# A change to a kernel

A Trainium2 kernel in raw Bass. Each change is traced through the code before it is run; then its result is given, and at the end why.

## The inputs

From the reference program:

~~~python
D_MODEL = 1024
BATCH = 1
SEQ = 512
DEPTH = 2
DEC_BATCH = 8
DEC_SEQ = 4
PAST_LEN = 2048
PAGE_SIZE = 128
SSM_GROUP = 16
N_GROUPS = D_MODEL // SSM_GROUP
SSM_STATE = 64
HEAD_DIM = 64
N_HEADS = D_MODEL // HEAD_DIM
N_KV_HEADS = 4
Q_PER_KV = N_HEADS // N_KV_HEADS
WINDOW = 128
NUM_BUCKETS = 32
MAX_DISTANCE = 128
D_FF = ((8 * D_MODEL // 3 + 127) // 128) * 128
CONV_WIDTH = 3
PLE_DIM = 256
N_A_LAYERS = DEPTH // 2
N_B_LAYERS = DEPTH - N_A_LAYERS
EPS = 1e-6
kernel_name = 'yoco_s5_swa_sink_convffn_step'
~~~

The reference program's inputs, by name, type and shape:

~~~text
x_prompt: float32 [1, 512, 1024]
x_sample: float32 [8, 4, 1024]
state_ssm_re: float32 [1, 8, 64, 64]
state_ssm_im: float32 [1, 8, 64, 64]
state_ffn_conv: float32 [2, 8, 2, 5632]
cache_k_win: float32 [8, 128, 4, 64]
cache_v_win: float32 [8, 128, 4, 64]
p_prompt: float32 [2, 1, 512, 256]
p_sample: float32 [2, 8, 4, 256]
g_mix: float32 [2, 1024]
g_ffn: float32 [2, 1024]
g_ple: float32 [2, 1024]
ssm_lam_re: float32 [1, 64, 64]
ssm_lam_im: float32 [1, 64, 64]
ssm_log_dt: float32 [1, 64]
ssm_b_re: float32 [1, 64, 64, 16]
ssm_b_im: float32 [1, 64, 64, 16]
ssm_c_re: float32 [1, 64, 16, 64]
ssm_c_im: float32 [1, 64, 16, 64]
ssm_d: float32 [1, 1024]
w_glu: float32 [1, 1024, 2048]
b_glu: float32 [1, 2048]
g_kv: float32 [1024]
w_k: float32 [1024, 256]
w_v: float32 [1024, 256]
k_norm: float32 [64]
w_q: float32 [1, 1024, 1024]
q_norm: float32 [1, 64]
sinks: float32 [1, 16]
w_o: float32 [1, 1024, 1024]
rel_bias: float32 [32, 16]
w_up: float32 [2, 1024, 5632]
conv_w: float32 [2, 3, 5632]
conv_b: float32 [2, 5632]
w_down: float32 [2, 2816, 1024]
w_ple_in: float32 [2, 256, 1024]
w_ple_gate: float32 [2, 1024, 1024]
~~~

## The kernel

This version passes the check below. Parts that the changes do not touch are left out, as marked.

~~~python
import math
from contextlib import ExitStack
import numpy as np
import concourse.bass as bass
from concourse import mybir
F32 = mybir.dt.float32
F32R = mybir.dt.float32r
I32 = mybir.dt.int32
ALU = mybir.AluOpType
ACT = mybir.ActivationFunctionType
AX_X = mybir.AxisListType.X
P = 128
D = 1024
KC = D // P
SEQ = 512
NSEQ = 8
STEPS = 4
NTOK = SEQ + NSEQ * STEPS
HT = NTOK // 2
HP = SEQ // 2
# ... lines 21 to 28 left out
FF = 2816
FC = FF // P
EXT = 2 + SEQ + NSEQ * (2 + STEPS)
CONV = EXT - 2
WKW = EXT + 4
TAIL0 = SEQ
KVH = 4
# ... lines 36 to 40 left out
PLE = 256
# ... lines 42 to 50 left out
V_GMIX, V_GFFN, V_GPLE, V_GKV, V_D, V_BGLU, V_KN, V_QN, V_N = 0, 16, 32, 48, 56, 64, 80, 81, 82
# ... lines 52 to 70 left out
    for row in range(P):
# ... lines 72 to 77 left out
        self.eng, self.sem, self.base, self.k, self.i, self.per = eng, sem, 0, 0, None, 0
    def link(self, ins):
        self.k += 1
        ins.then_inc(self.sem, 1)
        at = self.base + self.k
        self.eng.wait_ge(self.sem, at if self.i is None else self.i * self.per + at)
    def enter(self, i, per):
        self.base += self.k
        self.k, self.i, self.per = 0, i, per
# ... lines 87 to 90 left out
def build(nc, x_prompt, x_sample, state_ssm_re, state_ssm_im, state_ffn_conv, cache_k_win, cache_v_win,
# ... lines 92 to 96 left out
    with ExitStack() as ctx:
        sems = {}
        def shared(name):
            stage, _, what = name.partition("_")
            if stage in ("n0", "n1", "n2", "n3", "n4", "n5", "n6", "xq") and what:
# ... lines 102 to 107 left out
                return "norm_" + what, KC * ("n1", "n2", "n3", "xq", "n4", "n5").index(stage)
            if stage in ("up0", "up1"):
# ... lines 110 to 116 stand in the diff
            name, _ = shared(name)
            if name not in sems:
                sems[name] = ctx.enter_context(nc.semaphore(name))
            return sems[name]
        def before(name):
            return shared(name)[1]
        base = (nc.sbuf_base + 31) // 32 * 32
        room = (nc.sbuf_usable_end - base) // 32 * 32
        ctx.enter_context(nc.sbuf_tensor("arena", [P, room // 4 - 8], F32))
# ... lines 126 to 133 left out
        perm = Region(base)
        H = perm("H", [P, KC, NTOK])
        n_at = perm.at
        NH = perm("NH", [P, KC, NTOK], F32R)
        nl_at = perm.at
        NL = perm("NL", [P, KC, NTOK], F32R)
        RAW = perm("RAW", [P, 2, SLOT, P])
        SPL = perm("SPL", [P, 2, 2, SLOT, P], F32R)
        WK = perm("WK", [P, 4, WKW])
        RSTD = perm("RSTD", [P, NTOK])
# ... lines 144 to 146 left out
        VEC = perm("VEC", [P, V_N])
        CP = perm("CP", [P, 2, 4, FC * 2])
# ... lines 149 to 157 stand in the diff
        ph1 = Region(perm.at)
        EROT = ph1("EROT", [P, 2, PAIRS, NBLK])
# ... lines 160 to 167 left out
        PBD = ph1("PBD", [P, FQ, 2, 4, 32])
# ... lines 169 to 191 left out
        ff = Region(perm.at)
        AH = ff("AH", [P, FC, NTOK], F32R)
# ... lines 194 to 201 stand in the diff
        yst = Region(perm.at)
        YS = yst("YS", [P, 2, D])
        HSMP = yst("HSMP", [P, KC, 32])
        FSO = nc.alloc_sbuf_tensor_at("FSO", [PAIRS, 2, P], F32, offset=xs_at)
        VSO = nc.alloc_sbuf_tensor_at("VSO", [P, 2, 2, P], F32, offset=xs_at + 1024)
        PST = nc.alloc_sbuf_tensor_at("PST", [P, 5, PLE], F32, offset=fst.at + 32)
        at = Region(perm.at)
        QN = at("QN", [P, KC, NTOK])
        KN = at("KN", [P, 2, NTOK])
        VT = at("VT", [P, 2, NTOK])
# ... lines 212 to 225 left out
        VTS = at("VTS", [P, 2, 32])
        SM = at("SM", [P, 2, 6, 4])
        ux = Region(at.at)
        XQH = ux("XQH", [P, KC, NTOK], F32R)
        XQL = ux("XQL", [P, KC, NTOK], F32R)
# ... lines 231 to 234 left out
        ACC = ctx.enter_context(nc.psum_tensor("ACC", [P, 4, 512], F32))
        SS = ctx.enter_context(nc.psum_tensor("SS", [P, 2, 512], F32))
        MI = ctx.enter_context(nc.psum_tensor("MI", [P, 2, 512], F32))
        def acc(u):
            return ACC[:, 2 * u:2 * u + 2, 0:HT]
        def halves(row):
            return row.rearrange("p (h t) -> p h t", h=2)
        order = [("glu", 16), ("up0", 44), ("down0", 16), ("ple0", 8), ("kv", 4), ("q", 8), ("wo", 8),
                 ("up1", 44), ("down1", 16), ("ple1", 8)]
        first, at_ = {}, 0
# ... lines 245 to 247 left out
        def strip_of(name, n):
# ... lines 249 to 254 stand in the diff
            with nc.allow_non_contiguous_dma(reason="64 small elements"):
# ... lines 256 to 290 left out
                def turn(i, free):
                    for u in range(2):
                        if free:
                            sp.wait_ge(sem("split_done"), i * 2 + (strip_of(name, u) - 1))
                        todo = parts(i, u)
                        for dst, src in todo:
                            sp.dma_start(dst, src).then_inc(LOAD[u], 64 // len(todo))
# ... lines 298 to 392 left out
                    pool.wait_ge(sem("strip_done"), n - 1)
# ... lines 394 to 406 left out
        def _(pe):
            mm = nc.tensor.matmul
            tr = nc.tensor.transpose
            def turn(out, in_, rows):
                return tr(out, in_, IDN[0:rows, 0:rows])
# ... lines 412 to 442 left out
            def sumsq(name, m, start=False, stop=False):
                pe.wait_ge(sem(name + "_sq"), m + 1 + before(name + "_sq"))
                for h in range(2):
                    last = mm(SS[:, h, 0:HT], ONES[:], SQ[:, HT * h:HT * h + HT], start=start, stop=stop)
                last.then_inc(sem(name + "_summed"), 1)
# ... lines 448 to 516 left out
            def product(u, out, kt, k0, xh, xl, start, stop, w0=0, ready=None):
                for k in range(kt):
                    if ready:
                        pe.wait_ge(sem(ready), k0 + k + 1 + before(ready))
                    for n, (w, x) in enumerate(((0, xh), (0, xl), (1, xh))):
                        for h in range(2):
                            last = mm(out[:, h, :], SPL[:, u, w, w0 + k, :], x[:, k0 + k, HT * h:HT * h + HT],
                                      start=start and k == 0 and n == 0, stop=stop and k == kt - 1 and n == 2)
# ... lines 525 to 532 stand in the diff
                    product(u, acc(u), KC, 0, NH, NL, True, True, ready=ready if u == 0 else None).then_inc(sem("strip_done"), 1)
            pe.wait_ge(sem("v_taken"), KC)
            glu(0, ready="z_split", free=False)
# ... lines 536 to 564 stand in the diff
                        if free:
                            pe.wait_ge(sem(name + ("_gate", "_val")[u]), i + before(name + ("_gate", "_val")[u]))
# ... lines 567 to 573 stand in the diff
                name, norm, upn = "down%d" % l, "n%d" % (2 + 3 * l), "up%d" % l
                def one(i, v, first=False, start=False):
                    for u in range(2):
                        pe.wait_ge(sem("split_done"), i * 4 + (strip_of(name, 2 * v + u) + 1))
                        if u == 0 and not start:
                            pe.wait_ge(sem(norm + "_h"), i * 2 + (v - 1) + before(norm + "_h"))
                        last = product(u, acc(v), SLOT, SLOT * u, AH, AL, u == 0, u == 1,
                                       ready=upn + "_low" if first else None)
                        last.then_inc(sem("strip_done"), 1)
                pe.wait_ge(sem(upn + "_gate"), FC + before(upn + "_gate"))
                one(0, 0, True, True)
                pe.wait_ge(sem(upn + "_val"), FC + before(upn + "_val"))
                one(0, 1, False, True)
                sumsq(norm, 0, start=True)
                with pe.Fori(1, KC // 2) as i:
                    one(i, 0)
# ... lines 590 to 596 stand in the diff
                    for c in range(4):
                        last = turn(MI[0:18, g % 2, P * c:P * c + P], CT[:, 4 * g + c, :], P)
                    last.then_inc(sem("ct_made%d" % l), 1)
            def ple(l):
                name, norm = "ple%d" % l, "n%d" % (3 + 3 * l)
                def one(i, u, ready=None, start=False):
                    strip(name, i, u)
                    if not start:
# ... lines 605 to 614 stand in the diff
                    sumsq(norm, 0, start=True)
                with pe.Fori(1, KC // 2) as i:
                    one(i, 0)
                    if l == 0:
                        sumsq(norm, i * 2 - 1)
# ... lines 620 to 627 stand in the diff
            pe.wait_ge(sem("rb_dma"), 32)
# ... lines 629 to 636 left out
            for s in range(4):
                pe.wait_ge(sem("split_done"), strip_of("kv", s) + 1)
                if s >= 2:
# ... lines 640 to 645 stand in the diff
                pe.wait_ge(sem("split_done"), strip_of("q", s) + 1)
                pe.wait_ge(sem("kvq_taken"), s + 3)
                product(s % 2, acc(s % 2), KC, 0, XQH, XQL, True, True,
                        ready="xq_split" if s == 0 else None).then_inc(sem("strip_done"), 1)
# ... lines 650 to 653 left out
            pe.wait_ge(sem("head_done"), 2)
# ... lines 655 to 706 left out
            pe.wait_ge(sem("head_done"), KC + 2)
            pe.wait_ge(sem("kvq_taken"), 12)
# ... lines 709 to 765 left out
            def wo(i, u, start=False):
                strip("wo", i, u)
                if not start:
                    pe.wait_ge(sem("n4_h"), i * 2 + (u - 1) + before("n4_h"))
                product(u, acc(u), KC, 0, NH, NL, True, True).then_inc(sem("strip_done"), 1)
            pe.wait_ge(sem("att_taken"), NG + 1)
            pe.wait_ge(sem("att_max"), 4 * (NG + 1))
# ... lines 773 to 784 stand in the diff
            pe.wait_ge(sem("n6_h"), KC + before("n6_h"))
# ... lines 786 to 797 left out
        def _(act):
            chain = Chain(act, sem("act_chain"))
            A = nc.scalar.activation
            def copy(out, in_, **kw):
                return A(out, in_, ACT.Copy, **kw)
            def store(dst, src):
                act.dma_start(dst, src).then_inc(sem("out"), 16)
                outs[0] += 16
            def square(name, m, src, first=False, count=None):
                act.wait_ge(sem(name + "_h"), m + 1 + before(name + "_h"))
                if not first:
                    act.wait_ge(sem(name + "_summed"), m + before(name + "_summed"))
                A(SQ, src, ACT.Square).then_inc(sem(name + "_sq"), 1)
# ... lines 811 to 821 stand in the diff
            for m in range(KC):
                act.wait_ge(sem("x_made"), m + 1)
                copy(halves(H[:, m, :])[:, :, 0:HP], MI[:, m % 2, :].rearrange("p (h t) -> p h t", h=2)).then_inc(sem("x_turned"), 1)
            act.wait_ge(sem("x_made"), KC + 1)
            copy(H[:].rearrange("p m (h t) -> p m h t", h=2)[:, :, :, HP:HT],
                 ACC[:, 0, 0:256].rearrange("p (m h t) -> p m h t", m=KC, h=2)).then_inc(sem("x_turned"), 1)
# ... lines 828 to 862 left out
            def gelu(f):
                act.wait_ge(sem("y_taken"), f + 1)
                if f:
                    act.wait_ge(sem("z_split"), f)
                A(ZT, YT, ACT.Gelu_apprx_tanh).then_inc(sem("gelu_done"), 1)
                act.wait_ge(sem("gelu_done"), f + 1)
                copy(NH[:, f, :], ZT).then_inc(sem("z_high"), 1)
            for f in range(KC):
# ... lines 871 to 898 left out
                last.then_inc(sem("h0_placed"), 1)
# ... lines 900 to 906 stand in the diff
            copy(VSO[:].rearrange("p r h n -> p (r h n)"), MI[:, 0, :]).then_inc(sem("fs_out"), 1)
# ... lines 908 to 919 left out
            def gate(i):
                act.wait_ge(sem("strip_done"), i * 2 + 2)
                act.wait_ge(sem("glu_taken0"), i)
                A(halves(SG), acc(1), ACT.Sigmoid, bias=VEC[:, bass.ds(i + (V_BGLU + KC), 1)]).then_inc(sem("glu_taken1"), 1)
            act.wait_ge(sem("strip_done"), 2)
            act.wait_ge(sem("z_split"), KC)
# ... lines 926 to 971 stand in the diff
                act.wait_ge(sem("ct_done%d" % l), FC // 2 + before("ct_done%d" % l))
                store(conv_p[l, 0], CTO[0:2, :])
                store(conv_s[l].rearrange("b k n -> (b k) n"), CTO[2:18, :])
# ... lines 975 to 987 stand in the diff
# ... lines 988 to 990 left out
                with act.Fori(1, KC // 2) as i:
                    for u in range(2):
                        one(i * 2 + u)
                        sig(i * 2 + u, u)
# ... lines 995 to 1000 stand in the diff
# ... lines 1001 to 1009 left out
# ... lines 1010 to 1016 stand in the diff
# ... lines 1017 to 1019 left out
# ... lines 1020 to 1026 stand in the diff
                    act.wait_ge(sem("head_summed"), n)
                A(SQ, src, ACT.Square).then_inc(sem("head_sq"), 1)
            def head_root(n):
                act.wait_ge(sem("head_summed"), n + 1)
                if n:
# ... lines 1032 to 1051 stand in the diff
                    if n >= 1:
# ... lines 1053 to 1114 left out
            last.then_inc(sem("att_high"), 1)
# ... lines 1116 to 1122 stand in the diff
            act.wait_ge(sem("out"), outs[0])
            for b in range(5):
# ... lines 1125 to 1131 left out
                dst = y_prompt[0, P * b:P * b + P, :] if b < 4 else y_sample.rearrange("b t d -> (b t) d")
# ... lines 1133 to 1136 left out
        def _(dve):
# ... lines 1138 to 1140 left out
            TS = nc.vector.tensor_scalar
            cp = nc.vector.tensor_copy
            def STT(out, in0, scalar, in1, op0, op1):
                return nc.vector.scalar_tensor_tensor(out=out, in0=in0, scalar=scalar, in1=in1, op0=op0, op1=op1)
            M_, A_, S_ = ALU.mult, ALU.add, ALU.subtract
# ... lines 1146 to 1310 left out
            def skip(f):
                dve.wait_ge(sem("y_made"), f + 1)
                if f:
# ... lines 1314 to 1325 stand in the diff
                link(T(tv[0], H0[:, 0], a4[r], M_))
# ... lines 1327 to 1329 left out
                if r:
# ... lines 1331 to 1386 stand in the diff
                        link(STT(C, E[:, 1:1 + CONV], col(2), C, M_, A_))
                        STT(C, E[:, 0:CONV], col(1), C, M_, A_).then_inc(sem(name + ("_cg", "_cv")[u]), 1)
                    dve.wait_ge(sem(name + "_silu"), i + 1 + before(name + "_silu"))
                    dve.wait_ge(sem(name + "_cv"), i + 1 + before(name + "_cv"))
# ... lines 1391 to 1394 left out
                    T(halves(TT[:])[:, :, HP:HT].rearrange("p h (b t) -> p h b t", t=STEPS), smp(2), smp(3), M_).then_inc(sem(name + "_prod"), 1)
                    dve.wait_ge(sem(name + "_high"), i + 1 + before(name + "_high"))
                    T(AL[:, i, :], TT[:], AH[:, i, :].bitcast(F32), S_).then_inc(sem(name + "_low"), 1)
                    dve.wait_ge(sem(name + "_low"), i + 1 + before(name + "_low"))
                with dve.Fori(0, FC) as i:
# ... lines 1400 to 1439 stand in the diff
            dve.wait_ge(sem("snk_in"), 32)
# ... lines 1441 to 1461 left out
            def scale(g, w0, w):
# ... lines 1463 to 1469 left out
            def rest(g):
                kv, n = g // 4, g % 4
                rows = slice(HD * (kv % 2), HD * (kv % 2) + HD)
                tok = HT * (n // 2) + P * (n % 2)
                dve.wait_ge(sem("att_high"), g + 1)
                T(NL[rows, 4 * (kv // 2):4 * (kv // 2) + 4, tok:tok + P], SS[rows, g % 2, :].rearrange("p (r t) -> p r t", r=4),
                  NH[rows, 4 * (kv // 2):4 * (kv // 2) + 4, tok:tok + P].bitcast(F32), S_).then_inc(sem("att_taken"), 1)
# ... lines 1477 to 1488 left out
            for kv in range(KVH):
                rows = slice(HD * (kv % 2), HD * (kv % 2) + HD)
                for h in range(2):
                    dst = (slice(4 * (kv // 2), 4 * (kv // 2) + 4), slice(HT * h + HP, HT * h + HT))
                    last = T(NL[rows, dst[0], dst[1]].rearrange("p r (b t) -> p r b t", t=STEPS),
                             SS[rows, 0, P * kv + 64 * h:P * kv + 64 * h + 64].rearrange("p (b r t) -> p r b t", b=4, r=4),
                             NH[rows, dst[0], dst[1]].bitcast(F32).rearrange("p r (b t) -> p r b t", t=STEPS), S_)
# ... lines 1496 to 1502 stand in the diff
               H[:].rearrange("p m (h t) -> p m h t", h=2)[:, :, :, HP:HT]).then_inc(sem("hsmp"), 1)
# ... lines 1504 to 1525 left out
~~~

## The check

Each version is built for the chip and then run in the instruction-level simulator with its race detector on. The run must end, and the outputs must be finite and agree with the reference within bounds. A version can fail by a data race, a semaphore race, a deadlock, NaN or inf, wrong values, a read of memory that it has not written, or a refusal by the build. The simulator fills memory that was never written with NaN and refuses most reads of bytes that still belong to an earlier tile.

## Change 1, to the kernel above

~~~diff
--- before.py
+++ after.py
@@ -110,7 +110,7 @@
                 return "up_" + what, FC * int(stage[2])
             if stage in ("ple0", "ple1"):
                 return "ple_" + what, KC * int(stage[3])
-            if name[:-1] in ("cst_in", "ct_done", "ct_made", "cs_turned", "cs_done", "p_made", "p_high", "p_done"):
+            if name[:-1] in ("cst_in", "ct_done", "ct_made", "cs_turned", "cs_done", "p_made", "p_high", "p_done", "cs_low"):
                 return name[:-1], {"cst_in": 48, "ct_done": FC // 2, "ct_made": FC // 2}.get(name[:-1], 1) * int(name[-1])
             return name, 0
         def sem(name):
@@ -149,9 +149,9 @@
         EPSB = perm("EPSB", [P, 1])
         TIC2 = perm("TIC2", [P, 1])
         TIC = perm("TIC", [P, 1])
-        TT = RSTD
         SQ = WK[:, 0, 0:NTOK]
-        NT = [WK[:, 1, 0:NTOK], WK[:, 2, 0:NTOK]]
+        NEW = WK[:, 1, 0:NTOK]
+        GATE = WK[:, 2, 0:NTOK]
         SG = WK[:, 3, 0:NTOK]
         U = nc.alloc_sbuf_tensor_at("U", [P, KC, NTOK], F32, offset=n_at)
         PC = nc.alloc_sbuf_tensor_at("PC", [P, KC, NTOK], F32, offset=nl_at)
@@ -194,8 +194,9 @@
         AL = ff("AL", [P, FC, NTOK], F32R)
         PTH = ff("PTH", [P, 2, NTOK], F32R)
         PTL = ff("PTL", [P, 2, NTOK], F32R)
-        CSP = ff("CSP", [P, 2 * FC, 2 * NSEQ])
         CT = ff("CT", [P, 2 * FC, 18])
+        CSP = CT[:, :, 0:2 * NSEQ]
+        TT = ff("TT", [P, NTOK])
         fst = Region(perm.at)
         CST = fst("CST", [16, 2 * FF])
         CTO = nc.alloc_sbuf_tensor_at("CTO", [18, 2 * FF], F32, offset=perm.at)
@@ -249,6 +250,7 @@
             return n + first[name]
         block = ctx.enter_context(nc.Block())
         outs = [0]
+        outs_mid = [0]
         @block.sync
         def _(sp):
             LOAD = [sem("load0"), sem("load1")]
@@ -525,8 +527,10 @@
                 return last
             def strip(name, i, u, per=2):
                 pe.wait_ge(sem("split_done"), i * per + (strip_of(name, u) + 1))
-            def glu(i, ready=None, free=True):
+            def glu(i, ready=None, free=True, between=(None, None)):
                 for u in range(2):
+                    if between[u]:
+                        between[u](0)
                     strip("glu", i, u)
                     if free:
                         pe.wait_ge(sem("glu_taken%d" % u), i + before("glu_taken%d" % u))
@@ -536,29 +540,30 @@
             glu(1)
             pe.wait_ge(sem("y_taken"), KC)
             sumsq("n1", 0, start=True)
-            with pe.Fori(2, KC) as i:
+            with pe.Fori(2, KC - 1) as i:
                 glu(i)
                 sumsq("n1", i - 1)
-            sumsq("n1", KC - 1, stop=True)
-            def up(l):
+            def turn_past(l):
                 name = "up%d" % l
                 pe.wait_ge(sem("cst_in%d" % l), 48 + before("cst_in%d" % l))
                 if l == 0:
                     pe.wait_ge(sem("fs_out"), 1)
-                    pe.wait_ge(sem("glu_taken1"), KC)
-                    pe.wait_ge(sem("glu_taken0"), KC)
-                else:
-                    pe.wait_ge(sem("n4_h"), KC + before("n4_h"))
                 for c in range(2 * FC):
-                    last = turn(MI[:, c // FC, 16 * (c % FC):16 * (c % FC) + 16], CST[:, P * c:P * c + P], 16)
+                    turn(MI[:, c // FC, 16 * (c % FC):16 * (c % FC) + 16], CST[:, P * c:P * c + P], 16)
+                for c in range(2):
+                    last = turn(MI[:, c, 16 * FC:16 * FC + 32], PST[0:32, 4, P * c:P * c + P], 32)
                 last.then_inc(sem("cs_turned%d" % l), 1)
+            def turn_ple(l):
                 pe.wait_ge(sem("cs_done%d" % l), 1 + before("cs_done%d" % l))
+                pe.wait_ge(sem("cs_low%d" % l), 1 + before("cs_low%d" % l))
                 for c in range(2):
                     for b in range(4):
-                        turn(MI[:, c, P * b:P * b + P], PST[:, b, P * c:P * c + P], P)
-                for c in range(2):
-                    last = turn(ACC[:, 3, 32 * c:32 * c + 32], PST[0:32, 4, P * c:P * c + P], 32)
+                        last = turn(MI[:, c, P * b:P * b + P], PST[:, b, P * c:P * c + P], P)
                 last.then_inc(sem("p_made%d" % l), 1)
+            glu(KC - 1, between=(turn_past, turn_ple))
+            sumsq("n1", KC - 2)
+            def up(l):
+                name, norm = "up%d" % l, "n%d" % (1 + 3 * l)
                 def body(i, ready=None, free=True):
                     for u in range(2):
                         strip(name, i, u)
@@ -567,7 +572,10 @@
                         elif u == 1:
                             pe.wait_ge(sem("p_done%d" % l), 1 + before("p_done%d" % l))
                         product(u, acc(u), KC, 0, NH, NL, True, True, ready=ready if u == 0 else None).then_inc(sem("strip_done"), 1)
-                body(0, "n%d_split" % (1 + 3 * l), False)
+                        if not free and u == 0:
+                            sumsq(norm, KC - 1, stop=True)
+                pe.wait_ge(sem(norm + "_h"), KC + before(norm + "_h"))
+                body(0, norm + "_split", False)
                 with pe.Fori(1, FC) as i:
                     body(i)
             def down(l):
@@ -590,7 +598,6 @@
                     sumsq(norm, i * 2 - 1)
                     one(i, 1)
                     sumsq(norm, i * 2)
-                sumsq(norm, KC - 1, stop=True)
                 for g in range(FC // 2):
                     if g >= 2:
                         pe.wait_ge(sem("ct_done%d" % l), g - 1 + before("ct_done%d" % l))
@@ -605,10 +612,12 @@
                         pe.wait_ge(sem(norm + "_h"), i * 2 + (u - 1) + before(norm + "_h"))
                     product(u, acc(u), KC, 0, NH, NL, True, True, ready=ready)
                     if ready:
+                        sumsq("n%d" % (2 + 3 * l), KC - 1, stop=True)
                         pe.wait_ge(sem("ct_done%d" % l), FC // 2 + before("ct_done%d" % l))
                     else:
                         pe.wait_ge(sem(name + "_in"), i * 2 + u + before(name + "_in"))
                     product(u, MI[:, :, 0:HT], 2, 0, PTH, PTL, True, True, w0=KC).then_inc(sem("strip_done"), 1)
+                pe.wait_ge(sem("n%d_h" % (2 + 3 * l)), KC + before("n%d_h" % (2 + 3 * l)))
                 one(0, 0, "n%d_split" % (2 + 3 * l), True)
                 one(0, 1, None, True)
                 if l == 0:
@@ -620,8 +629,6 @@
                     one(i, 1)
                     if l == 0:
                         sumsq(norm, i * 2)
-                if l == 0:
-                    sumsq(norm, KC - 1, stop=True)
             up(0)
             down(0)
             ple(0)
@@ -640,6 +647,8 @@
                     pe.wait_ge(sem("kvq_taken"), s - 1)
                 product(s % 2, acc(s % 2), KC, 0, NH, NL, True, True,
                         ready="n3_split" if s == 0 else None).then_inc(sem("strip_done"), 1)
+                if s == 0:
+                    sumsq("n3", KC - 1, stop=True)
                 if s in (1, 2):
                     head_sums(s - 1)
             for s in range(KC):
@@ -773,12 +782,17 @@
             wo(0, 0, True)
             wo(0, 1, True)
             sumsq("n4", 0, start=True)
-            with pe.Fori(1, KC // 2) as i:
+            with pe.Fori(1, KC // 2 - 1) as i:
                 wo(i, 0)
                 sumsq("n4", i * 2 - 1)
                 wo(i, 1)
                 sumsq("n4", i * 2)
-            sumsq("n4", KC - 1, stop=True)
+            turn_past(1)
+            wo(KC // 2 - 1, 0)
+            sumsq("n4", KC - 3)
+            turn_ple(1)
+            wo(KC // 2 - 1, 1)
+            sumsq("n4", KC - 2)
             up(1)
             down(1)
             ple(1)
@@ -811,11 +825,10 @@
             def root(name):
                 act.wait_ge(sem(name + "_summed"), KC + before(name + "_summed"))
                 A(halves(RSTD[:]), SS[:, :, 0:HT], ACT.Sqrt, bias=EPSB[:], scale=1.0 / D).then_inc(sem(name + "_root"), 1)
-            def high(name, dst):
-                with act.Fori(0, KC // 2) as i:
-                    for u in range(2):
-                        act.wait_ge(sem(name + "_nt"), i * 2 + (u + 1) + before(name + "_nt"))
-                        copy(dst[:, i * 2 + u, :], NT[u]).then_inc(sem(name + "_high"), 1)
+            def high(name, of, g0, dst):
+                with act.Fori(0, KC) as i:
+                    act.wait_ge(sem(of + "_h"), i + 1 + before(of + "_h"))
+                    A(dst[:, i, :], H[:, i, :], ACT.Copy, scale=VEC[:, bass.ds(i + g0, 1)]).then_inc(sem(name + "_high"), 1)
             for r in range(2):
                 act.wait_ge(sem("c_made"), r + 1)
                 copy(CAC[:, 0, r].rearrange("p q c -> p (q c)"), ACC[:, 2 + r, :]).then_inc(sem("c_turned"), 1)
@@ -900,7 +913,9 @@
                 if f:
                     act.wait_ge(sem("y_made"), f)
                     expand_c(f, 1, 4, CBD[:], "cbd_ready")
-                    gelu(f - 1)
+                if f >= 2:
+                    gelu(f - 2)
+            gelu(KC - 2)
             gelu(KC - 1)
             act.wait_ge(sem("fs_turned"), 1)
             copy(FSO[:].rearrange("q r n -> q (r n)"), MI[0:PAIRS, 1, 0:256])
@@ -926,46 +941,44 @@
             A(halves(SG), acc(1), ACT.Sigmoid, bias=VEC[:, V_BGLU + KC:V_BGLU + KC + 1]).then_inc(sem("glu_taken1"), 1)
             gate(1)
             square("n1", 0, H[:, 0, :], True)
-            with act.Fori(2, KC) as i:
+            with act.Fori(2, KC - 1) as i:
                 gate(i)
                 square("n1", i - 1, H[:, i - 1, :])
+            def take_small(l):
+                act.wait_ge(sem("cs_turned%d" % l), 1 + before("cs_turned%d" % l))
+                for a in range(2):
+                    copy(CSP[:, FC * a:FC * a + FC, :], MI[:, a, 0:16 * FC].rearrange("p (c n) -> p c n", n=16))
+                copy(PTH[:].rearrange("p c (h t) -> p c h t", h=2)[:, :, :, HP:HT],
+                     MI[:, :, 16 * FC:16 * FC + 32].rearrange("p c (h t) -> p c h t", h=2)).then_inc(sem("cs_done%d" % l), 1)
+                act.wait_ge(sem("p_made%d" % l), 1 + before("p_made%d" % l))
+                for c in range(2):
+                    last = copy(halves(PTH[:, c, :])[:, :, 0:HP], MI[:, c, :].rearrange("p (h t) -> p h t", h=2))
+                last.then_inc(sem("p_high%d" % l), 1)
+            take_small(0)
+            square("n1", KC - 2, H[:, KC - 2, :])
+            gate(KC - 1)
+            high("n1", "n1", V_GFFN, NH)
             square("n1", KC - 1, H[:, KC - 1, :])
             def up(l):
                 name, n0, norm = "up%d" % l, first["up%d" % l], "n%d" % (1 + 3 * l)
-                act.wait_ge(sem("cs_turned%d" % l), 1 + before("cs_turned%d" % l))
-                for a in range(2):
-                    last = copy(CSP[:, FC * a:FC * a + FC, :].rearrange("p c n -> p (c n)"), MI[:, a, 0:16 * FC])
-                last.then_inc(sem("cs_done%d" % l), 1)
-                act.wait_ge(sem("p_made%d" % l), 1 + before("p_made%d" % l))
-                for c in range(2):
-                    copy(halves(PTH[:, c, :])[:, :, 0:HP], MI[:, c, :].rearrange("p (h t) -> p h t", h=2))
-                copy(PTH[:].rearrange("p c (h t) -> p c h t", h=2)[:, :, :, HP:HT],
-                     ACC[:, 3, 0:64].rearrange("p (c h t) -> p c h t", c=2, h=2)).then_inc(sem("p_high%d" % l), 1)
                 root(norm)
-                high(norm, NH)
-                def body(i, start=False):
-                    for u, what in enumerate(("_gate", "_val")):
-                        act.wait_ge(sem("strip_done"), i * 2 + (n0 + u + 1))
-                        if not start:
-                            act.wait_ge(sem(name + ("_cg", "_cv")[u]), i + before(name + ("_cg", "_cv")[u]))
-                        E = WK[:, u, :]
-                        copy(E[:, 2:2 + SEQ].rearrange("p (h t) -> p h t", h=2), acc(u)[:, :, 0:HP])
-                        copy(E[:, 2 + SEQ:EXT].rearrange("p (h b s) -> p h b s", h=2, s=6)[:, :, :, 2:6],
-                             acc(u)[:, :, HP:HT].rearrange("p h (b t) -> p h b t", t=STEPS)).then_inc(sem(name + what), 1)
+                def body(i):
                     act.wait_ge(sem(name + "_cg"), i + 1 + before(name + "_cg"))
                     A(WK[:, 2, 0:CONV], WK[:, 2, 0:CONV], ACT.Silu).then_inc(sem(name + "_silu"), 1)
                     act.wait_ge(sem(name + "_prod"), i + 1 + before(name + "_prod"))
                     copy(AH[:, i, :], TT[:]).then_inc(sem(name + "_high"), 1)
-                body(0, True)
-                with act.Fori(1, FC) as i:
+                with act.Fori(0, FC) as i:
                     body(i)
-            def chunk_squares(name):
-                square(name, 0, H[:, 0, :], True)
-                with act.Fori(1, KC) as i:
-                    square(name, i, H[:, i, :])
+            def chunk_squares(name, g0=None):
+                with act.Fori(0, KC) as i:
+                    act.wait_ge(sem(name + "_h"), i + 1 + before(name + "_h"))
+                    if g0 is not None:
+                        A(NH[:, i, :], H[:, i, :], ACT.Copy, scale=VEC[:, bass.ds(i + g0, 1)]).then_inc(sem(name + "_high"), 1)
+                    A(SQ, H[:, i, :], ACT.Square).then_inc(sem(name + "_sq"), 1)
+                    act.wait_ge(sem(name + "_summed"), i + 1 + before(name + "_summed"))
             def down(l):
                 norm = "n%d" % (2 + 3 * l)
-                chunk_squares(norm)
+                chunk_squares(norm, V_GPLE + KC * l)
                 for g in range(FC // 2):
                     act.wait_ge(sem("ct_made%d" % l), g + 1 + before("ct_made%d" % l))
                     copy(CTO[:, 512 * g:512 * g + 512], MI[0:18, g % 2, :]).then_inc(sem("ct_done%d" % l), 1)
@@ -975,13 +988,12 @@
             def ple(l):
                 name, norm, nxt, n0 = "ple%d" % l, "n%d" % (2 + 3 * l), "n%d" % (3 + 3 * l), first["ple%d" % l]
                 root(norm)
-                high(norm, NH)
                 def one(m, start=False):
-                    act.wait_ge(sem("strip_done"), m + (n0 + 1))
+                    act.wait_ge(sem(name + "_raw"), m + 1 + before(name + "_raw"))
                     if not start:
                         act.wait_ge(sem(name + "_in"), m + before(name + "_in"))
                 def sig(m, u):
-                    A(halves(SG), acc(u), ACT.Sigmoid).then_inc(sem(name + "_sig"), 1)
+                    A(SG, GATE, ACT.Sigmoid).then_inc(sem(name + "_sig"), 1)
                 one(0, True)
                 sig(0, 0)
                 one(1)
@@ -995,6 +1007,8 @@
                         if l == 0:
                             square(nxt, i * 2 + (u - 1), H[:, i * 2 + (u - 1), :])
                 if l == 0:
+                    act.wait_ge(sem("strip_done"), n0 + KC)
+                    high("n3", "n3", V_GKV, NH)
                     square(nxt, KC - 1, H[:, KC - 1, :])
             up(0)
             down(0)
@@ -1010,7 +1024,6 @@
             act.wait_ge(sem("rb_done"), 1)
             act.dma_start(bias_rows, RBR[:].unsqueeze(1).to_broadcast([16, P, BW])).then_inc(sem("rows_out"), 16)
             root("n3")
-            high("n3", NH)
             act.wait_ge(sem("rows_out"), 16)
             flat = bias_rows.rearrange("h a n -> h (a n)")
             def window(h0, h1, rows, cols):
@@ -1020,7 +1033,7 @@
             for b in range(NSEQ):
                 for k in range(KVH):
                     act.dma_start(SBT[16 * b:16 * b + 16, k, :], window(RQ * k, RQ * k + RQ, STEPS, WIN + STEPS)).then_inc(sem("sbt_in"), 16)
-            high("xq", XQH)
+            high("xq", "n3", V_GMIX + KC, XQH)
             def head_square(n):
                 src = KN[:, n, :] if n < 2 else QN[:, n - 2, :]
                 if n:
@@ -1032,20 +1045,8 @@
                     act.wait_ge(sem("head_done"), n)
                 A(halves(SG), SS[:, :, 0:HT], ACT.Sqrt, bias=EPSB[:], scale=1.0 / HD).then_inc(sem("head_root"), 1)
             for s in range(12):
-                act.wait_ge(sem("strip_done"), first["kv"] + s + 1)
                 if s == 0:
-                    act.wait_ge(sem("xq_split"), KC + before("xq_split"))
-                    act.wait_ge(sem("out"), outs[0])
-                a = acc(s % 2)
-                if s < 2:
-                    copy(KN[:, s, 0:SEQ].rearrange("p (h t) -> p h t", h=2), a[:, :, 0:HP])
-                    last = copy(KN[:, s, SEQ:NTOK].rearrange("p (h t) -> p h t", h=2), a[:, :, HP:HT])
-                elif s < 4:
-                    copy(halves(VT[:, s - 2, :]), a)
-                    last = copy(VTS[:, s - 2, :].rearrange("p (h t) -> p h t", h=2), a[:, :, HP:HT])
-                else:
-                    last = copy(halves(QN[:, s - 4, :]), a)
-                last.then_inc(sem("kvq_taken"), 1)
+                    outs_mid[0] = outs[0]
                 act.wait_ge(sem("kvq_taken"), s + 1)
                 n = s if s < 2 else s - 2
                 if s < 2 or s >= 4:
@@ -1116,7 +1117,15 @@
             act.wait_ge(sem("att_out"), NG + 1)
             act.wait_ge(sem("out"), outs[0])
             load_ffn(1)
-            chunk_squares("n4")
+            with act.Fori(0, KC - 2) as i:
+                act.wait_ge(sem("n4_h"), i + 1 + before("n4_h"))
+                A(SQ, H[:, i, :], ACT.Square).then_inc(sem("n4_sq"), 1)
+                act.wait_ge(sem("n4_summed"), i + 1 + before("n4_summed"))
+            take_small(1)
+            square("n4", KC - 2, H[:, KC - 2, :])
+            act.wait_ge(sem("strip_done"), first["up1"])
+            high("n4", "n4", V_GFFN + KC, NH)
+            square("n4", KC - 1, H[:, KC - 1, :])
             up(1)
             down(1)
             ple(1)
@@ -1314,12 +1323,15 @@
                     dve.wait_ge(sem("gelu_done"), f)
                 STT(YT.rearrange("p (c i) -> p i c", i=STEPS), U[:, f, :].rearrange("p (i c) -> p i c", i=STEPS),
                     VEC[:, V_D + f:V_D + f + 1], YV, M_, A_).then_inc(sem("y_taken"), 1)
+            def rest(f):
                 dve.wait_ge(sem("z_high"), f + 1)
                 T(NL[:, f, :], ZT, NH[:, f, :].bitcast(F32), S_).then_inc(sem("z_split"), 1)
             for f in range(KC):
                 scan(f)
                 if f:
                     skip(f - 1)
+                if f >= 2:
+                    rest(f - 2)
             a4 = [pr(j).unsqueeze(1).to_broadcast([P, NSEQ, PAIRS]) for j in (A4_RE, A4_IM)]
             tv = [V[:, j].rearrange("p q c -> p (q c)")[:, 0:NSEQ * PAIRS].rearrange("p (b q) -> p b q", b=NSEQ) for j in range(2)]
             for r in range(2):
@@ -1331,56 +1343,60 @@
                     last.then_inc(sem("fs_ready"), 1)
                 else:
                     link(last)
+            rest(KC - 2)
             skip(KC - 1)
-            with dve.Fori(0, KC) as i:
+            rest(KC - 1)
+            def glu(i):
                 dve.wait_ge(sem("strip_done"), i * 2 + 2)
                 dve.wait_ge(sem("glu_taken1"), i + 1)
-                STT(halves(NT[0]), acc(0), VEC[:, bass.ds(i + V_BGLU, 1)], halves(SG), A_, M_).then_inc(sem("glu_taken0"), 1)
+                bias = VEC[:, V_BGLU + i:V_BGLU + i + 1] if isinstance(i, int) else VEC[:, bass.ds(i + V_BGLU, 1)]
+                STT(halves(NEW), acc(0), bias, halves(SG), A_, M_).then_inc(sem("glu_taken0"), 1)
                 dve.wait_ge(sem("glu_taken0"), i + 1)
-                T(H[:, i, :], H[:, i, :], NT[0], A_).then_inc(sem("n1_h"), 1)
+                T(H[:, i, :], H[:, i, :], NEW, A_).then_inc(sem("n1_h"), 1)
                 dve.wait_ge(sem("n1_h"), i + 1 + before("n1_h"))
-            def normalize(name, g0, lo, hi, done):
-                def chunk(m, u, later=True):
-                    if later:
-                        dve.wait_ge(sem(done), m - 1 + before(done))
-                    STT(NT[u], H[:, m, :], VEC[:, bass.ds(m + g0, 1)] if later else VEC[:, g0 + m:g0 + m + 1], RSTD[:],
-                        M_, M_).then_inc(sem(name + "_nt"), 1)
-                def rest(m, u):
-                    dve.wait_ge(sem(name + "_high"), m + 1 + before(name + "_high"))
-                    T(lo[:, m, :], NT[u], hi[:, m, :].bitcast(F32), S_).then_inc(sem(done), 1)
-                chunk(0, 0, False)
-                chunk(1, 1, False)
-                rest(0, 0)
-                with dve.Fori(1, KC // 2) as i:
-                    chunk(i * 2, 0)
-                    rest(i * 2 - 1, 1)
-                    chunk(i * 2 + 1, 1)
-                    rest(i * 2, 0)
-                rest(KC - 1, 1)
+            def take_small(l):
+                dve.wait_ge(sem("cs_done%d" % l), 1 + before("cs_done%d" % l))
+                for c in range(2):
+                    last = T(halves(PTL[:, c, :])[:, :, HP:HT], MI[:, c, 16 * FC:16 * FC + 32].rearrange("p (h t) -> p h t", h=2),
+                             halves(PTH[:, c, :])[:, :, HP:HT].bitcast(F32), S_)
+                last.then_inc(sem("cs_low%d" % l), 1)
+                dve.wait_ge(sem("p_high%d" % l), 1 + before("p_high%d" % l))
+                for c in range(2):
+                    last = T(halves(PTL[:, c, :])[:, :, 0:HP], MI[:, c, :].rearrange("p (h t) -> p h t", h=2),
+                             halves(PTH[:, c, :])[:, :, 0:HP].bitcast(F32), S_)
+                last.then_inc(sem("p_done%d" % l), 1)
+            with dve.Fori(0, KC - 1) as i:
+                glu(i)
+            take_small(0)
+            glu(KC - 1)
+            def low(name, m, g0, hi, lo):
+                dve.wait_ge(sem(name + "_high"), m + 1 + before(name + "_high"))
+                STT(lo[:, m, :], H[:, m, :], VEC[:, bass.ds(m + g0, 1)], hi[:, m, :].bitcast(F32), M_, S_).then_inc(sem(name + "_split"), 1)
+            def lows(name, g0, hi, lo):
+                with dve.Fori(0, KC) as i:
+                    low(name, i, g0, hi, lo)
             def up(l):
                 name = "up%d" % l
-                dve.wait_ge(sem("p_high%d" % l), 1 + before("p_high%d" % l))
-                for c in range(2):
-                    T(halves(PTL[:, c, :])[:, :, 0:HP], MI[:, c, :].rearrange("p (h t) -> p h t", h=2),
-                      halves(PTH[:, c, :])[:, :, 0:HP].bitcast(F32), S_)
-                    last = T(halves(PTL[:, c, :])[:, :, HP:HT], ACC[:, 3, 32 * c:32 * c + 32].rearrange("p (h t) -> p h t", h=2),
-                             halves(PTH[:, c, :])[:, :, HP:HT].bitcast(F32), S_)
-                last.then_inc(sem("p_done%d" % l), 1)
                 norm = "n%d" % (1 + 3 * l)
+                lows(norm, V_GFFN + KC * l, NH, NL)
                 reciprocal_root(norm)
-                normalize(norm, V_GFFN + KC * l, NL, NH, norm + "_split")
-                dve.wait_ge(sem(norm + "_split"), KC + before(norm + "_split"))
                 for u in range(2):
                     link(nc.vector.memset(WK[:, u, 0:2], 0.0))
+                n0 = first[name]
                 def body(i, start=False):
                     for u, what in enumerate(("_gate", "_val")):
                         E, C = WK[:, u, :], WK[:, 2 + u, 0:CONV]
                         ch = i + FC * u
+                        dve.wait_ge(sem("strip_done"), i * 2 + (n0 + u + 1))
+                        T(E[:, 2:2 + SEQ].rearrange("p (h t) -> p h t", h=2), acc(u)[:, :, 0:HP], halves(RSTD[:])[:, :, 0:HP], M_)
+                        T(E[:, 2 + SEQ:EXT].rearrange("p (h b s) -> p h b s", h=2, s=6)[:, :, :, 2:6],
+                          acc(u)[:, :, HP:HT].rearrange("p h (b t) -> p h b t", t=STEPS),
+                          halves(RSTD[:])[:, :, HP:HT].rearrange("p h (b t) -> p h b t", t=STEPS), M_).then_inc(sem(name + what), 1)
                         dve.wait_ge(sem(name + what), i + 1 + before(name + what))
-                        link(cp(E[:, 2 + SEQ:EXT].rearrange("p (b s) -> p b s", s=6)[:, :, 0:2],
-                                CSP[:, ch, :].rearrange("p (b s) -> p b s", s=2)))
-                        cp(CT[:, ch, :].rearrange("p (j s) -> p j s", s=2),
-                           E[:, TAIL0:TAIL0 + 54].rearrange("p (j s) -> p j s", s=6)[:, :, 0:2])
+                        link(TS(E[:, 2 + SEQ:EXT].rearrange("p (b s) -> p b s", s=6)[:, :, 0:2],
+                                CSP[:, ch, :].rearrange("p (b s) -> p b s", s=2), 1.0, None, M_))
+                        TS(CT[:, ch, :].rearrange("p (j s) -> p j s", s=2),
+                           E[:, TAIL0:TAIL0 + 54].rearrange("p (j s) -> p j s", s=6)[:, :, 0:2], 1.0, None, M_)
                         def col(vec):
                             return CP[:, l, vec, bass.ds(ch, 1)] if not start else CP[:, l, vec, ch:ch + 1]
                         link(TS(C, E[:, 2:2 + CONV], col(3), col(0), M_, A_))
@@ -1400,40 +1416,62 @@
                     chain.enter(i, 6)
                     body(i)
                     chain.leave(FC)
-            def add_chunks(stage, norm, per):
+            def add_chunks(stage, norm, per, g0=None):
                 with dve.Fori(0, KC // 2) as i:
                     for u in range(2):
                         dve.wait_ge(sem("strip_done"), i * (2 * per) + (first[stage] + per * (u + 1)))
                         T(halves(H[:, i * 2 + u, :]), acc(u), halves(H[:, i * 2 + u, :]), A_).then_inc(sem(norm + "_h"), 1)
+                        if g0 is not None:
+                            dve.wait_ge(sem(norm + "_h"), i * 2 + (u + 1) + before(norm + "_h"))
+                            low(norm, i * 2 + u, g0, NH, NL)
             def ple(l):
                 name, norm, nxt = "ple%d" % l, "n%d" % (2 + 3 * l), "n%d" % (3 + 3 * l)
+                n0 = first[name]
                 reciprocal_root(norm)
-                normalize(norm, V_GPLE + KC * l, NL, NH, norm + "_split")
-                dve.wait_ge(sem(norm + "_split"), KC + before(norm + "_split"))
-                with dve.Fori(0, KC) as i:
-                    dve.wait_ge(sem(name + "_sig"), i + 1 + before(name + "_sig"))
-                    T(halves(NT[0]), MI[:, :, 0:HT], halves(SG), M_).then_inc(sem(name + "_in"), 1)
-                    dve.wait_ge(sem(name + "_in"), i + 1 + before(name + "_in"))
-                    T(H[:, i, :], H[:, i, :], NT[0], A_).then_inc(sem(nxt + "_h"), 1)
-                    dve.wait_ge(sem(nxt + "_h"), i + 1 + before(nxt + "_h"))
+                def one(i, u):
+                    m = i * 2 + u
+                    dve.wait_ge(sem("strip_done"), m + (n0 + 1))
+                    T(halves(GATE), acc(u), halves(RSTD[:]), M_).then_inc(sem(name + "_raw"), 1)
+                    dve.wait_ge(sem(name + "_sig"), m + 1 + before(name + "_sig"))
+                    T(halves(NEW), MI[:, :, 0:HT], halves(SG), M_).then_inc(sem(name + "_in"), 1)
+                    dve.wait_ge(sem(name + "_in"), m + 1 + before(name + "_in"))
+                    T(H[:, m, :], H[:, m, :], NEW, A_).then_inc(sem(nxt + "_h"), 1)
+                    dve.wait_ge(sem(nxt + "_h"), m + 1 + before(nxt + "_h"))
+                with dve.Fori(0, KC // 2) as i:
+                    one(i, 0)
+                    one(i, 1)
             up(0)
-            add_chunks("down0", "n2", 2)
+            add_chunks("down0", "n2", 2, V_GPLE)
             dve.wait_ge(sem("strip_done"), first["ple0"])
             nc.vector.memset(RB[NBUCK:NBUCK + 1, :], NEG).then_inc(sem("rb_mask"), 1)
             ple(0)
+            lows("n3", V_GKV, NH, NL)
             reciprocal_root("n3")
-            normalize("n3", V_GKV, NL, NH, "n3_split")
-            dve.wait_ge(sem("n3_split"), KC + before("n3_split"))
-            normalize("xq", V_GMIX + KC, XQL, XQH, "xq_split")
+            lows("xq", V_GMIX + KC, XQH, XQL)
             link(TS(VEC[:, V_QN:V_QN + 1], VEC[:, V_QN:V_QN + 1], HD ** -0.5, None, M_))
-            for n in range(10):
+            def head(n):
                 dve.wait_ge(sem("head_root"), n + 1)
                 link(nc.vector.reciprocal(SG, SG))
                 row, g = (KN[:, n, :], V_KN) if n < 2 else (QN[:, n - 2, :], V_QN)
-                if n < 2:
-                    STT(row, row, VEC[:, g:g + 1], SG, M_, M_).then_inc(sem("head_done"), 1)
+                STT(row, row, VEC[:, g:g + 1], SG, M_, M_).then_inc(sem("head_done"), 1)
+            for s in range(12):
+                dve.wait_ge(sem("strip_done"), first["kv"] + s + 1)
+                if s == 0:
+                    dve.wait_ge(sem("out"), outs_mid[0])
+                a, rs = acc(s % 2), halves(RSTD[:])
+                if s < 2:
+                    T(KN[:, s, 0:SEQ].rearrange("p (h t) -> p h t", h=2), a[:, :, 0:HP], rs[:, :, 0:HP], M_)
+                    last = T(KN[:, s, SEQ:NTOK].rearrange("p (h t) -> p h t", h=2), a[:, :, HP:HT], rs[:, :, HP:HT], M_)
+                elif s < 4:
+                    T(halves(VT[:, s - 2, :]), a, rs, M_)
+                    last = T(VTS[:, s - 2, :].rearrange("p (h t) -> p h t", h=2), a[:, :, HP:HT], rs[:, :, HP:HT], M_)
                 else:
-                    STT(row, row, VEC[:, g:g + 1], SG, M_, M_).then_inc(sem("head_done"), 1)
+                    last = T(halves(QN[:, s - 4, :]), a, rs, M_)
+                last.then_inc(sem("kvq_taken"), 1)
+                n = s if s < 2 else s - 2
+                if (s < 2 or s >= 4) and n >= 1:
+                    head(n - 1)
+            head(9)
             NG = 16
             dve.wait_ge(sem("bias_in"), 16)
             dve.wait_ge(sem("sbt_in"), 16 * NSEQ * KVH)
@@ -1496,7 +1534,7 @@
             last.then_inc(sem("att_taken"), 1)
             add_chunks("wo", "n4", 1)
             up(1)
-            add_chunks("down1", "n5", 2)
+            add_chunks("down1", "n5", 2, V_GPLE + KC)
             ple(1)
             dve.wait_ge(sem("out"), outs[0])
             cp(HSMP[:].rearrange("p m (h t) -> p m h t", h=2),
~~~

### Trace

1. Hunks in order.
- `shared`: `cs_low` gets per-layer offset 1.
- Layout: `NT` becomes `NEW` (WK 1) and `GATE` (WK 2). `CSP` becomes a view of `CT`. `TT` leaves `RSTD` for its own bytes in `ff`.
- `outs_mid`: a Python cell.
- PE: `turn_past`/`turn_ple` move into glu strip 7 and into wo. The last `sumsq` of n1 to n4 moves behind the first product of the following stage.
- ACT: `high` scales `H` directly, `gelu` lags one more f, `take_small` is added, and `chunk_squares` also writes `NH` and waits on `_summed` inside its loop.
- DVE: `rest` lags, `take_small`, `low`/`lows`, RSTD applied on PSUM results in up, ple and kv/q, and `kvq_taken` moves to DVE.

2. Names. `ple0_raw` maps to `ple_raw` with offset 8l. `cs_low1` maps to `cs_low` with offset 1. `xq_high` waits on `n3_h`, which exists. Each has one producing engine. Closed.

3. Layout in bytes from `perm.at`. AH and AL take 2 x 47872 = 95744, and PTH and PTL take 2 x 4352, giving 104448. Before: CSP 2816, then CT 3168, end 110432. After: CT 3168 ends at 107616, and TT 2176 ends at 109792. The total shrinks and stays inside the old range.
Does the `CT` tail write destroy history still needed? For channel ch, the CSP read is `link(TS(E..., CSP[:, ch, :]...))`, and the link waits before `TS(CT[:, ch, :]...)` writes. Other channels have other rows. Closed by the link.

4. gelu pipeline. At f=2 DVE runs scan(2), then skip(1) (`y_made` 2, `gelu_done` 1), then rest(0) (`z_high` 1). ACT at f=2 waits `y_made` 2, expands c, then runs gelu(0), needing `y_taken` 1 from skip(0) at DVE f=1. At f=7 ACT gelu(5) needs `z_split` 5, which is rest(4) at DVE f=6. After the loop, gelu(6) needs `y_taken` 7 and `z_split` 6 from DVE f=7, rest(6) follows, then skip(7) needs `gelu_done` 7, then gelu(7), rest(7). No cycle in the printed waits. Where ZT and YT lie, and what scan touches, is left out.

5. glu end. The PE loop runs i=2..6, ending with `sumsq("n1", 5)`, which needs `n1_sq` 6. ACT at i=6 does gate(6) and square 5, so that is met.
`turn_past(0)` then fills MI columns 0..351 and 352..383, below 512. ACT copies and raises `cs_done`, and DVE subtracts and raises `cs_low`. PE waits for both before `turn_ple` overwrites MI. DVE waits `p_high` and raises `p_done`. PE then does strip 7 u=1, ACT square 6 needs `n1_summed` 6, and gate(7) needs `strip_done` 16. All met. The issuing of the CST load is in left-out lines.
Is `NH` overwritten while glu still reads it? `high` comes after gate(7), whose `strip_done` 16 is the last glu product. Closed.

6. Start of up(0). PE waits `n1_h` 8, then the product waits on `n1_split`. ACT `high` completes all eight, DVE `lows` follows, and ACT square 7 needs `n1_summed` 7, given by `sumsq("n1", KC - 2)`. PE then runs `sumsq(norm, 7, stop=True)` after the u=0 product, reaching 8, and `root` proceeds. This deferral works because ACT needs nothing from a later PE point first.
WK 0 is memset and written by DVE only after `reciprocal_root`, behind the root and so behind the last read of SQ. Closed.

7. up body. DVE multiplies `acc(u)` (PSUM) by `RSTD` (SBUF) into SBUF: one PSUM input, legal. Links per body are 3 per u, so 6, matching `chain.enter(i, 6)`. `TT` no longer overwrites `RSTD`, which now lives through all 22 trips. Closed.

8. down(0). Here the last sum is deferred across the CT transposes. Does ACT need it earlier?
PE: `sumsq(norm, 0)`, then for i=1..3 `sumsq(i*2-1)` and `sumsq(i*2)`, so m = 0..6, seven increments of `n2_summed`. The removed line was `sumsq(norm, KC - 1, stop=True)`. Directly after comes `for g in range(FC // 2)` with `if g >= 2: pe.wait_ge(sem("ct_done%d" % l), g - 1 + ...)`.
ACT: `chunk_squares(norm, V_GPLE + KC * l)` runs `act.Fori(0, KC)`, each trip ending in `act.wait_ge(sem(name + "_summed"), i + 1 + before(...))`.

9. Values for l=0. Trip i=0 waits for 1 past the offset: m=0 supplies it. Trip i=3 waits for 4: m=3 supplies it. Trip i=6 waits for 7: m=6 supplies it. Trip i=7 writes NH 7, squares (`n2_sq` 8), and waits for 8, while the count is 7. With an offset of 16 from n0's and n1's eight sums each, the wait is for 24 against 23.
The eighth increment exists only in `ple`: `if ready: sumsq("n%d" % (2 + 3 * l), KC - 1, stop=True)`, issued by PE after `down` ends.

10. Can PE reach `ple`? g=0 and g=1 go without a wait and bring `ct_made0` to 2. g=2 waits for `ct_done0` >= 1. `ct_done` is incremented in ACT `down`, `copy(CTO..., MI[0:18, g % 2, :]).then_inc(sem("ct_done%d" % l), 1)`, which stands after `chunk_squares`. ACT is held at i=7. So PE waits for ACT's first CT copy, and ACT waits for PE's eighth sum. FC // 2 = 11, so the g=2 wait is always reached.

11. Could another engine free either side? Only `last.then_inc(sem(name + "_summed"), 1)` in PE raises the sum, and the printed `ct_done` increment is ACT's. The old `chunk_squares` waited only for m sums before square m and never for the eighth, and PE issued that sum before the g loop, so the new in-loop wait plus the moved sum creates the cycle. Each engine's sequencer holds its stream at its own wait, so later instructions cannot help. The cycle is in values, not timing.

12. Remaining places, briefly. n4 uses `act.Fori(0, KC - 2)`: six trips needing 6 sums. PE gives m=0 and, for i=1..2, m=1..4, only five before `turn_past(1)`, but `turn_past(1)` needs no ACT step after that wait (the load is earlier), and `wo(3, 0)` then `sumsq("n4", 5)` supplies the sixth before `turn_ple`. That closes. down(1) repeats the cycle of step 10. In kv the same DVE queue produces `kvq_taken` and serves `head`, whose root needs `head_summed` from PE and head n-1 done. No printed cycle.

13. Weighing. The fault in steps 8 to 10 is certain on every schedule and met in layer 0's down stage. No printed access before it is unordered; the earlier doubts are where ZT and YT lie, what scan touches and where the CST load is issued. The forecast is a hang with ACT at `n2_summed` and PE at `ct_done0`.

Verdict before the run: it deadlocks (chance of passing: 3 in 100).

### Result

The version deadlocked.

~~~text
DeadlockException: Deadlock detected!
simulate(): machine quiescent with 43 timeline(s) still parked — deadlock:
  core 0 I-3442: parked on SemWait { wait: SyncWait { sync_type: semaphore, id: 169, ant_name: Some("ct_done"), wait_mode: sem_ge_imm, wait_value: Some(1), wait_reg: None }, receive_overhead_ns: 29 }
  core 0 I-3463: parked on DeviceAc
~~~

## Trying a fix

Steps 8 to 10: `ct_done` at wait value 1 is PE's `g == 2` wait in `down(0)`; the second parked line is cut. The wait must precede the next `SQ` write. Separately, DVE never calls `take_small(1)`, so `turn_ple(1)` would stop at `cs_low`; that is mended too.

~~~diff
--- before.py
+++ after.py
@@ -975,6 +975,6 @@
                     if g0 is not None:
                         A(NH[:, i, :], H[:, i, :], ACT.Copy, scale=VEC[:, bass.ds(i + g0, 1)]).then_inc(sem(name + "_high"), 1)
+                    act.wait_ge(sem(name + "_summed"), i + before(name + "_summed"))
                     A(SQ, H[:, i, :], ACT.Square).then_inc(sem(name + "_sq"), 1)
-                    act.wait_ge(sem(name + "_summed"), i + 1 + before(name + "_summed"))
             def down(l):
                 norm = "n%d" % (2 + 3 * l)
@@ -1533,5 +1533,13 @@
                              NH[rows, dst[0], dst[1]].bitcast(F32).rearrange("p r (b t) -> p r b t", t=STEPS), S_)
             last.then_inc(sem("att_taken"), 1)
-            add_chunks("wo", "n4", 1)
+            def wo_chunk(i, u):
+                dve.wait_ge(sem("strip_done"), i * 2 + (first["wo"] + u + 1))
+                T(halves(H[:, i * 2 + u, :]), acc(u), halves(H[:, i * 2 + u, :]), A_).then_inc(sem("n4_h"), 1)
+            with dve.Fori(0, KC // 2 - 1) as i:
+                wo_chunk(i, 0)
+                wo_chunk(i, 1)
+            wo_chunk(KC // 2 - 1, 0)
+            take_small(1)
+            wo_chunk(KC // 2 - 1, 1)
             up(1)
             add_chunks("down1", "n5", 2, V_GPLE + KC)
~~~

At i=7 ACT now needs only seven sums, so it reaches the CT copies, and `root` still waits for all eight. DVE raises `cs_low` and `p_done` for layer 1 between chunks 6 and 7 of wo; PE's `turn_ple(1)` needs `cs_low`, and `up(1)` needs `p_done`. The counts of `strip_done` and `n4_h` stay as they were. The risk lies in overlaps or counts in left-out lines, mainly the layer 1 buffers; the printed order closes. Chance of passing: 80 in 100.

The patched version passed the check.

The run confirms that the two hunks together remove the deadlock; neither was tested alone, so the run does not prove the `take_small(1)` hunk, though the printed counts require it. The patched version was not run on a chip. The patch cures the fault: `root` still waits for all eight sums. It gives up no overlap and no part of the change; only the last pair of wo chunks is unrolled. `down(1)` is mended through the same helper.

## Why change 1 failed

The deciding rule comes from the code: no increment can come from behind a wait that depends on it. Before the change, `square` asked only for the sums of earlier chunks, and PE issued the last sum ahead of its CT turns.

The second hunk rests on a second rule, also from the code: a wait whose count is offset per layer needs its increment in every layer. Before the change PE had no wait on `cs_low`, and DVE's part of this work stood inside `up(l)`, which both layers call.

A chip would hang too, since the wait values do not depend on timing; this was not run.

The trace in hindsight. The forecast was right, and steps 8 to 10 decided it.

Step 12 is false where it says of n4 "That closes." The sum count it gives (five, then a sixth) is right, but `turn_ple(1)` waits for `cs_low` >= 1 + 1 = 2. DVE calls only `take_small(0)`, so `cs_low` stops at 1. That is a second certain deadlock, later in the program and not reached by the failing run. The patched version calls `take_small(1)` on DVE between wo chunks 6 and 7. The place matters: `cs_done` for layer 1 comes only after ACT has its sixth n4 sum, and chunk 7 is not computed until PE has passed `turn_ple(1)`.

Step 2 checked the offset of `cs_low1` but not whether layer 1 has an increment. Step 1 also names too few moved sums: the last `sumsq` of n5 moves too, from `down(1)` into `ple(1)`, which is why `down(1)` repeats the cycle.

Steps 4 and 5 left open where `ZT` and `YT` lie and where the CST load is issued; the patched version passed with both as they were.

To carry over. When a semaphore increment is deferred into a later stage, compare the largest wait value in the earlier stage with the increments issued before that stage's other handshakes. When a helper is split across engines and called per layer, check that every engine calls it for every layer.
